# A change to a kernel

A Trainium2 kernel in Tile for eight cores. Each change is traced through the code before it is run; then its result is given, and at the end why.

## The inputs

From the reference program:

~~~python
D_MODEL = 1024
BATCH = 1
SEQ = 256
DEPTH = 2
GRID_W = 64
CTX_LEN = 256
HEAD_DIM = 64
ROPE_THETA = 10000.0
EPS = 1e-6
NEG_INF = -1e30
Q_BLOCK = 128
POOL_GROUPS = 4
POOL_GROUP_DIM = 64
POOL_DIM = POOL_GROUPS * POOL_GROUP_DIM
POOL_WINDOWS = (2, 4, 8, 16)
B_Q_HEADS = 12
B_KV_HEADS = 4
D_IN_EVEN = POOL_DIM + (B_Q_HEADS + 2 * B_KV_HEADS) * HEAD_DIM
D_MIX_EVEN = POOL_DIM + B_Q_HEADS * HEAD_DIM
C_Q_HEADS = 16
C_KV_HEADS = 4
WINDOW = 128
D_IN_ODD = (C_Q_HEADS + 2 * C_KV_HEADS) * HEAD_DIM
D_MIX_ODD = C_Q_HEADS * HEAD_DIM
PEER_HEADS = 8
PEER_NKEYS = 128
PEER_N_EXPERTS = PEER_NKEYS * PEER_NKEYS
PEER_DKEY = 256
PEER_TOPK = 16
PEER_CHUNK = 128
N_EVEN = (DEPTH + 1) // 2
N_ODD = DEPTH // 2
kernel_name = "hybrid_pool_gqa_swa_peer_dit"
_drawn_inputs = setup_float32
def setup_float32(seed: int = 0) -> dict:
    key = jax.random.key(0)
    ks = jax.random.split(key, 24)
    D = D_MODEL
    nrm = jax.random.normal
    f32 = jnp.float32
    return {
        "x": nrm(ks[0], (BATCH, SEQ, D), f32),
        "c": nrm(ks[1], (BATCH, D), f32),
        "ctx": nrm(ks[2], (BATCH, CTX_LEN, D), f32),
        "c_ctx": nrm(ks[3], (D,), f32),
        "ada_w": nrm(ks[4], (DEPTH, D, 6 * D), f32) * (0.5 * D ** -0.5),
        "ada_b": nrm(ks[5], (DEPTH, 6 * D), f32) * 0.02,
        "norm1_g": 1.0 + 0.05 * nrm(ks[6], (DEPTH, D), f32),
        "norm2_g": 1.0 + 0.05 * nrm(ks[7], (DEPTH, D), f32),
        "final_g": 1.0 + 0.05 * nrm(ks[8], (D,), f32),
        "e_w_in": nrm(ks[9], (N_EVEN, D, D_IN_EVEN), f32) * D ** -0.5,
        "e_q_norm_g": 1.0 + 0.05 * nrm(ks[10], (N_EVEN, HEAD_DIM), f32),
        "e_k_norm_g": 1.0 + 0.05 * nrm(ks[11], (N_EVEN, HEAD_DIM), f32),
        "e_pool_w": nrm(ks[12], (N_EVEN, POOL_GROUPS, POOL_GROUP_DIM, POOL_GROUP_DIM), f32) * POOL_GROUP_DIM ** -0.5,
        "e_pool_scale": 1.0 + 0.1 * nrm(ks[13], (N_EVEN, POOL_DIM), f32),
        "e_w_out": nrm(ks[14], (N_EVEN, D_MIX_EVEN, D), f32) * D_MIX_EVEN ** -0.5,
        "o_w_in": nrm(ks[15], (N_ODD, D, D_IN_ODD), f32) * D ** -0.5,
        "o_sink": nrm(ks[16], (N_ODD, C_Q_HEADS), f32) * 0.5,
        "o_w_out": nrm(ks[17], (N_ODD, D_MIX_ODD, D), f32) * D_MIX_ODD ** -0.5,
        "p_w_q": nrm(ks[18], (DEPTH, D, PEER_HEADS * PEER_DKEY), f32) * D ** -0.5,
        "p_keys1": nrm(ks[19], (DEPTH, PEER_NKEYS, PEER_DKEY // 2), f32) * (PEER_DKEY // 2) ** -0.5,
        "p_keys2": nrm(ks[20], (DEPTH, PEER_NKEYS, PEER_DKEY // 2), f32) * (PEER_DKEY // 2) ** -0.5,
        "p_u": nrm(ks[21], (DEPTH, PEER_N_EXPERTS, D), f32) * D ** -0.5,
        "p_v": nrm(ks[22], (DEPTH, PEER_N_EXPERTS, D), f32),
    }
def setup_float32(seed=0):
    import zlib
    import numpy as np
    out = dict(_drawn_inputs(seed))
    spreads = {}
    factors = {'e_q_norm_g': 3.848, 'e_k_norm_g': 4.708, 'o_sink': 32.169}
    for name, (base, spread) in spreads.items():
        noise = np.random.default_rng([zlib.crc32(name.encode()), seed]).standard_normal(out[name].shape)
        drawn = base * np.exp(spread * noise) if base else spread * noise
        out[name] = jnp.asarray(drawn.astype(out[name].dtype))
    for name, factor in factors.items():
        out[name] = (out[name] * factor).astype(out[name].dtype)
    return out
def setup_inputs():
    return {k: jnp.asarray(v).astype(jnp.bfloat16) for k, v in setup_float32(0).items()}
~~~

## The kernel

This version passes the check below. Parts that the changes do not touch are left out, as marked.

~~~python
import numpy as np
import ml_dtypes
from concourse import bass, mybir
F32 = mybir.dt.float32
F16 = mybir.dt.float16
BF = mybir.dt.bfloat16
U32 = mybir.dt.uint32
ALU = mybir.AluOpType
ACTF = mybir.ActivationFunctionType
AX = mybir.AxisListType
GROUPS = [list(range(8))]
ALL8 = ("core_a", "core_b", "hbm")
EPS = 1e-6
def input_shard_spec():
    return {
        "x": (None, ALL8, None),
        "ctx": (None, ALL8, None),
        "ada_w": (None, None, ALL8),
        "ada_b": (None, ALL8),
        "p_w_q": (None, None, ALL8),
        "p_u": (None, ALL8, None),
        "p_v": (None, ALL8, None),
    }
def _tables():
# ... lines 25 to 63 left out
    sel = np.tile(np.eye(16), (8, 1))
# ... lines 65 to 69 left out
    packi = np.tile(packi[None], (128, 1))
    return rope, perm, bones, pool, mask, onehot, sel, packi
def kernel(tc, ins, outs):
    nc = tc.nc
    V, S, T, G, SP = nc.vector, nc.scalar, nc.tensor, nc.gpsimd, nc.sync
    rope_n, perm_n, bones_n, pool_n, mask_n, onehot_n, sel_n, packi_n = _tables()
    bfn = ml_dtypes.bfloat16
    rope_d = nc.inline_tensor(rope_n.reshape(8, 128, 64), name="rope_c")
# ... lines 78 to 85 left out
    with ExitStack() as es:
        pool = es.enter_context(tc.tile_pool(name="sb", bufs=1))
        E_ = mybir.EngineType
        es.enter_context(tc.manual_schedule(engines={E_.PE, E_.Activation, E_.DVE, E_.SP}))
        psp = es.enter_context(tc.tile_pool(name="ps", bufs=8, space=bass.MemoryType.PSUM))
        def ps(shape, dt=F32):
            return psp.tile(shape, dt, name="bank", tag="bank")
        def sb(shape, dt, name, bufs=None, tag=None):
            return pool.tile(shape, dt, name=name, tag=tag or name, bufs=bufs or 1)
        def t4(shape, dt, name):
            return sb(shape, dt, name, tag="t4", bufs=8)
        def t2(shape, dt, name):
            return sb(shape, dt, name, tag="t2", bufs=8)
        def warm(n):
            j = ps([128, 256])
            for _ in range(n):
                T.matmul(j[:], identb, bfc[:], start=True, stop=True)
        def bc(ap, axis, n):
            a = ap.unsqueeze(axis)
            shp = list(a.shape)
            shp[axis] = n
            return a.to_broadcast(shp)
        def gate(dma, on):
            tc.add_manual_dep(dma.ins, on.ins.name,
                              mybir.DependencyInfo(mybir.DependencyClass.Sync, mybir.DependencyReason.DATA),
                              reason="pace the prefetch")
        def gather(*sets):
            outs_ = [o for _, os_ in sets for o in os_]
            with tc.collective(replica_groups=GROUPS, shared_outs=[o[:] for o in outs_], sems=len(sets)) as cc:
                tots = []
                for sem, (pairs, _) in zip(cc.sems, sets):
                    tot = 0
                    for kind, o, i, pat in pairs:
                        tot += cc.remote_dma_broadcast_einops(o, i, remote_sem=sem, **{kind: pat})
                    tots.append(tot)
                for sem, tot, (_, os_) in zip(cc.sems, tots, sets):
                    cc.wait_inc(sem, tot, acquire=[o[:] for o in os_])
        NATLOG = "natural_log_exp_and_others"
        cvec = sb([128, 2, 8], BF, "cvec")
        bfc = sb([128, 256], BF, "bfc")
        xin = t2([64, 1024], BF, "xin")
        def load_ada(l, on=None, small=None):
            t = sb([128, 8, 768], BF, f"ada{l}", tag="ab"[l] + "16")
            src = ins["ada_w"][l].rearrange("(p k) n -> p k n", k=8)
# ... lines 130 to 153 left out
        w_in = ins["e_w_in"][0].rearrange("(c p) n -> p c n", p=128)
        wk = sb([128, 8, 256], BF, "wk0", tag="w4", bufs=3)
        SP.dma_start(out=wk[:], in_=w_in[:, :, 1024:1280])
# ... lines 157 to 169 left out
        def ada_mm(p, w, j, k0_, k1_):
            for k in range(k0_, k1_):
                mm = T.matmul(p[:, j, :], w[:, k, 128 * j:128 * j + 128], silh[:, k, :], start=k == k0_, stop=k == k1_ - 1)
            return mm
        def ada_bias(l, src):
            own = sb([128, 6, 2], F32, f"mown{l}")
            return own, V.tensor_tensor(own[:], src[:], bc(vT[:, 32 + 6 * l:38 + 6 * l], 2, 2), ALU.add)
        def ada_send(l, own):
            al = sb([128, 8, 12], F32, f"mall{l}")
            gather(([("repeat", al[:], own[:].rearrange("p j s -> p (j s)"), "R p f -> S p R f")], [al]))
            return al
        def ada_mods(l, al):
            m = al[:].rearrange("p r (j s) -> p (r j) s", s=2).rearrange("p (m c) s -> p m c s", m=6)
            a1 = sb([128, 8, 2], F32, f"a1_{l}")
            a2 = sb([128, 8, 2], F32, f"a2_{l}")
            for a, mi, gi in ((a1, 1, 8 * l), (a2, 4, 16 + 8 * l)):
                V.scalar_tensor_tensor(a[:], m[:, mi], 1.0, bc(vT[:, gi:gi + 8], 2, 2), ALU.add, ALU.mult)
            return dict(sh1=m[:, 0], a1=a1[:], g1=m[:, 2], sh2=m[:, 3], a2=a2[:], g2=m[:, 5])
        def row_scale(sq, nt):
            p = ps([128, 64])
            for c in range(8):
                T.matmul(p[:, 0:nt], onesb, sq[:, c, 0:nt], start=c == 0, stop=c == 7)
            ln = sb([128, 64], F32, "nln")
            S.activation(ln[:, 0:nt], p[:, 0:nt], ACTF.Ln, bias=eps[:], scale=1.0 / 1024)
            rs = sb([128, 64], F32, "nrs")
            S.activation(rs[:, 0:nt], ln[:, 0:nt], ACTF.Exp, scale=-0.5)
            return rs
        def stats(t0, t1):
            sq = t2([128, 8, 64], BF, "nsq")
            S.activation(sq[:, :, 0:t1 - t0], xT[:, :, t0:t1], ACTF.Square)
            return row_scale(sq, t1 - t0)
# ... lines 201 to 223 left out
        V.tensor_tensor(mown[:], adap[3][:], mown[:], ALU.add)
        for h in range(2):
            SP.dma_start(out=vecsB[h:h + 1, :].rearrange("a (b d) -> a b d", b=2),
                         in_=(ins["e_q_norm_g"], ins["e_k_norm_g"])[h][:, :].unsqueeze(1).to_broadcast([1, 2, 64]))
        SP.dma_start(out=vecsB[2:4, :], in_=ins["e_pool_scale"][:, :].rearrange("l (c p) -> (l c) p", p=128))
        SP.dma_start(out=vecsB[4:12, :], in_=ins["final_g"][:].rearrange("(c p) -> c p", p=128))
        f32c = sb([128, 256], F32, "f32c")
        SP.dma_start(out=f32c[:], in_=f32c_d[:, :])
        permf, bonesf = f32c[:, 0:128], f32c[:, 128:256]
        pid = SP.partition_id()
        ropec = sb([128, 2, 32], F32, "ropec")
        SP.dma_start(out=ropec[:], in_=rope_d[bass.ds(pid, 1), :, :].rearrange("o p (a t) -> (o p) a t", a=2))
        wq = sb([128, 8, 768], BF, "wq0", tag="b16")
        for gp in range(2):
            for h in range(2):
                gate(SP.dma_start(out=wq[:, 4 * h:4 * h + 4, 384 * gp:384 * gp + 384],
                                  in_=w_in[:, 4 * h:4 * h + 4, 256 + 384 * gp:640 + 384 * gp]), own0)
        wu = sb([128, 8, 256], BF, "wu0", tag="w4", bufs=3)
        SP.dma_start(out=wu[:], in_=w_in[:, :, 0:256])
        wv = sb([128, 8, 256], BF, "wv0", tag="w4", bufs=3)
        al0 = ada_send(0, mown)
        def sv_(ap, nt):
            return ap.rearrange("p c (s t) -> p c s t", s=nt // 32)
        def norm_begin(a, b, nt, name):
            return dict(a=a, b=b, nt=nt, xa=t2([128, 8, 64], F32, "xa"), sq=t2([128, 8, 64], BF, "nsq"),
                        h=sb([128, 8, nt], F16, name, tag="hT"))
        def norm_part(n, t0, t1, fold=True):
            S.activation(n["sq"][:, :, t0:t1], xT[:, :, t0:t1], ACTF.Square)
            for s_ in range(t0 // 32, (t1 + 31) // 32):
                c0, c1 = max(t0, 32 * s_), min(t1, 32 * s_ + 32)
                V.tensor_tensor(n["xa"][:, :, c0:c1], xT[:, :, c0:c1], bc(n["a"][:, :, s_], 2, c1 - c0), ALU.mult)
        def norm_all(n, cs):
            nt = n["nt"]
            S.activation(n["sq"][:, cs, 0:nt], xT[:, cs, 0:nt], ACTF.Square)
            V.tensor_tensor(sv_(n["xa"][:, cs, 0:nt], nt), sv_(xT[:, cs, 0:nt], nt), bc(n["a"][:, cs, 0:nt // 32], 3, 32), ALU.mult)
        def norm_end(n, filler=lambda: None):
            nt, ns, xa, h, b = n["nt"], n["nt"] // 32, n["xa"], n["h"], n["b"]
            rs = row_scale(n["sq"], nt)
            extra = filler()
            for c0 in (0, 4):
                cs = slice(c0, c0 + 4)
                V.tensor_tensor(xa[:, cs, 0:nt], xa[:, cs, 0:nt], bc(rs[:, 0:nt], 1, 4), ALU.mult)
                n["last"] = V.tensor_tensor(sv_(h[:, cs], nt), sv_(xa[:, cs, 0:nt], nt), bc(b[:, cs, 0:ns], 3, 32), ALU.add)
            return h, extra
        def rope_begin(src, nch):
            p = ps([128, nch, 32])
            T.matmul(p[:], permf, src, start=True, stop=True)
            ra = t2([128, 10, 32], F32, "rope1")
            V.tensor_tensor(ra[:, 0:nch], src, bc(ropec[:, 0], 1, nch), ALU.mult)
            return p, ra
        def rope_mid(p, nch):
            rb = t2([128, 10, 32], F32, "rope2")
            V.tensor_tensor(rb[:, 0:nch], p[:], bc(ropec[:, 1], 1, nch), ALU.mult)
            return rb
        def rope_end(p, ra, nch, dst):
            rb = rope_mid(p, nch)
            return V.tensor_tensor(dst, ra[:, 0:nch], rb[:, 0:nch], ALU.add)
        def rope_apply(src, nch, dst):
            return rope_end(*rope_begin(src, nch), nch, dst)
        def load_u(l):
            raw = sb([128, 16, 1024], BF, f"rawU{l}", tag="big", bufs=2)
            UT = sb([128, 16, 8, 128], BF, f"UT{l}", tag="big", bufs=2)
            return raw, UT
        def load_u_piece(l, raw, k, on=None):
            d = SP.dma_start(out=raw[:, 2 * k:2 * k + 2, :],
                             in_=ins["p_u"][l, 256 * k:256 * k + 256, :].rearrange("(e p) d -> p e d", p=128))
            if on is not None:
                gate(d, on)
        def tr_pe(raw, e):
            up = ps([128, 8, 128], BF)
            for c in range(8):
                T.transpose(up[:, c, :], raw[:, e, 128 * c:128 * c + 128], identb)
            return up
        def tr_ev(UT, e, up, act):
            (S.copy if act else V.tensor_copy)(UT[:, e], up[:])
        def transpose_u(raw, UT, e, act):
            tr_ev(UT, e, tr_pe(raw, e), act)
        def load_v(l, on, k0_=0, k1_=8, Vt=None):
            if Vt is None:
                Vt = sb([128, 16, 1024], BF, f"Vt{l}", tag="big", bufs=2)
            for k in range(k0_, k1_):
                d = SP.dma_start(out=Vt[:, 2 * k:2 * k + 2, :],
                                 in_=ins["p_v"][l, 256 * k:256 * k + 256, :].rearrange("(e p) d -> p e d", p=128))
                gate(d, on)
            return Vt
        def load_pq(l, on=None):
            pwq = sb([128, 8, 256], BF, f"pwq{l}", tag="w4", bufs=3)
            kin = sb([128, 2, 128], BF, f"kin{l}", tag="kin")
            for d in (SP.dma_start(out=pwq[:], in_=ins["p_w_q"][l].rearrange("(c p) n -> p c n", p=128)),
                      SP.dma_start(out=kin[:, 0, :], in_=ins["p_keys1"][l]),
                      SP.dma_start(out=kin[:, 1, :], in_=ins["p_keys2"][l])):
                if on is not None:
                    gate(d, on)
            return pwq, kin
        def prep_keys(l, kin):
            kp = ps([128, 2, 128], BF)
            for h in range(2):
                T.transpose(kp[:, h, :], kin[:, h, :], identb)
            kT = sb([128, 2, 128], BF, f"kT{l}")
            V.tensor_copy(kT[:], kp[:])
            return kT
        def exchange_kv(kt, nv, cols):
            kv = t4([128, 8, 2, 64], F16, "kall")
            uvall = t4([128, 4, 512], F16, "uvall")
            gather(([("repeat", kv[:].rearrange("p r g t -> p r (g t)"), kt, "R p f -> S p R f")], [kv]))
            def send_v():
                gather(([("repeat", uvall[:, q, cols], nv[16 * q:16 * q + 16, :], "R p f -> S (R p) f") for q in range(4)], [uvall]))
            return kv, uvall, send_v
        def keyview(kall, par, gp, q0, q1):
            return kall[64 * par:64 * par + 64, :, gp, 16 * q0:16 * q1].rearrange("p r (q t) -> p q r t", t=16)
        mixT = sb([128, 8, 64], F16, "mixT")
        def out_proj(w, nt, g1, n, filler, ev):
            ns = nt // 32
            yps = []
            for c0 in (0, 4):
                yp = ps([128, 4, nt])
                for c in range(4):
                    for k in range(8):
                        T.matmul(yp[:, c, :], w[:, k, 128 * (c0 + c):128 * (c0 + c) + 128], mixT[:, k, 0:nt], start=k == 0, stop=k == 7)
                yps.append(yp)
            ups = filler()
            for c0 in (0, 4):
                yp = yps[c0 // 4]
                cs = slice(c0, c0 + 4)
                ty = t2([128, 4, 64], F32, "ty")
                V.tensor_tensor(sv_(ty[:, :, 0:nt], nt), sv_(yp[:], nt), bc(g1[:, cs, 0:ns], 3, 32), ALU.mult)
                V.tensor_tensor(xT[:, cs, 0:nt], xT[:, cs, 0:nt], ty[:, :, 0:nt], ALU.add)
                norm_all(n, cs)
                ev(c0, ups)
        def peer(l, NT, pwq, kT, UT, h2T, g2, hooks):
            C = NT // 16
            run = lambda k: hooks[k]() if k in hooks else None
            run2 = lambda k, x: hooks[k](x) if k in hooks else None
            h2 = [sb([128, 8, 4, NT], F16, "h2" + x, tag="h2" + x) for x in "ab"]
            gather(*[([("repeat", h2[i][:].rearrange("p r c t -> p r (c t)"), h2T[:, 4 * i:4 * i + 4, :].rearrange("p c t -> p (c t)"),
                        "R p f -> S p R f")], [h2[i]]) for i in range(2)])
            qT = t2([128, 2, C, 8, 16], F16, "qT")
            qps = [ps([128, 8, NT]) for _ in range(2)]
            for i in range(2):
                for h in range(2):
                    for c in range(4):
                        mm = T.matmul(qps[h][:], pwq[:, 4 * i + c, 128 * h:128 * h + 128], h2[i][:, :, c, :],
                                       start=i + c == 0, stop=i * c == 3)
                        qmm = mm if i + h + c == 0 else qmm
            late = hooks["late"]
            trA = [(e, hooks["tr"](e)) for e in late[:C // 2]]
            for h in range(2):
                qv = qps[h][:].rearrange("p r (c t) -> p c r t", t=16)
                if h:
                    S.copy(qT[:, h], qv)
                else:
                    V.tensor_copy(qT[:, h], qv)
            hooks["qmm"](qmm)
            for e, up in trA:
                tr_ev(UT, e, up, True)
            spk = t4([128, C, 2, 128], U32, "spk")
            for h in range(2):
                scp = ps([128, C, 128])
                for c in range(C):
                    T.matmul(scp[:, c, :], qT[:, h, c], kT[:, h, :], start=True, stop=True)
                V.scalar_tensor_tensor(spk[:, :, h, :], scp[:].bitcast(U32), 0xFFFFFF80, bc(iota1, 1, C), ALU.bitwise_and, ALU.bitwise_or)
            for e in late[C // 2:]:
                tr_ev(UT, e, hooks["tr"](e), True)
            A = sb([128, C, 16, 8, 16], F16, f"A{l}", tag="a16")
            def dense_pe(e):
                ap_ = ps([128, 8, NT])
                for c in range(8):
                    T.matmul(ap_[:], UT[:, e, c, :], h2[c // 4][:, :, c % 4, :], start=c == 0, stop=c == 7)
                return ap_
            def dense_act(e, ap_):
                S.activation(A[:, :, e], ap_[:].rearrange("p r (c t) -> p c r t", t=16), ACTF.Gelu)
            def dense(e):
                dense_act(e, dense_pe(e))
            n0, n1, ahead = (5, 7, (10, 12, 14, 15)) if C == 4 else (5, 7, (11, 16))
            aps = []
            for e in range(n0):
                aps.append(dense_pe(e))
                if C == 4:
                    dense_act(e, aps[e])
                run(("dense", e))
            v = sb([128, C, 2, 16], F32, "v16")
            spf = spk[:].bitcast(F32)
            for c, h in [(c, h) for h in range(2) for c in range(0, C, 2)]:
                tmps = [sb([128, 128], F32, "mrt", bufs=2) for _ in range(2)]
                for i in range(2):
                    V.max(v[:, c + i, h, 0:8], spf[:, c + i, h, :])
                for i in range(2):
                    V.match_replace(tmps[i][:], v[:, c + i, h, 0:8], spf[:, c + i, h, :], -3.0e38)
                for i in range(2):
                    V.max(v[:, c + i, h, 8:16], tmps[i][:])
# ... lines 414 to 429 left out
            L = sb([128, C, 48], F16, "L")
# ... lines 431 to 440 left out
            V.tensor_scalar(eu[:], v[:].bitcast(U32), 0x7F, None, ALU.bitwise_and)
            ex = (t4 if C == 4 else t2)([128, C, 2, 16, 16], F16, "ex")
            for h in range(2):
                G.tensor_copy(ex[:, :, h], bc(eu[:, :, h, :], 3, 16))
# ... lines 445 to 467 left out
            LT = t2([48, 8, C, 16], F16, "LT")
# ... lines 469 to 475 left out
            def outer(O1, O2, Gs, b, act):
                gp_ = ps([128, 4, 128])
                for k in range(4):
                    T.matmul(gp_[:, k, :], O2[:, :, 4 * b + k], O1[:, :, 4 * b + k], start=True, stop=True)
                (S.copy if act else V.tensor_copy)(Gs[:, :, 4 * b:4 * b + 4], gp_[:].rearrange("p k e -> p e k"))
            def send_g(Gs):
                Gr = t4([128, 8, 16, 16], F16, "Gr")
                gather(([("rearrange", Gr[:].rearrange("p r e t -> p r (e t)"), Gs[:].rearrange("p (s e) t -> p s (e t)", s=8),
                          "R p S f -> S p R f")], [Gr]))
                Grs.append(Gr)
            def expand(c, O1, O2):
                Gs = t4([128, 128, 16], F16, "Gs")
                for b in range(4):
                    outer(O1, O2, Gs, b, C == 4 or b % 2 == 0)
                send_g(Gs)
            def weigh(c):
                for e0 in range(0, 16, 16 if c else 4):
                    e_ = slice(e0, e0 + (16 if c else 4))
                    V.tensor_tensor(A[:, c, e_], A[:, c, e_], Grs[c][:].rearrange("p r e t -> p e r t")[:, e_], ALU.mult)
# ... lines 495 to 546 left out
            def finish_part(c, prs, k0_, k1_, between=lambda: None):
                ts = slice(16 * c, 16 * c + 16)
                tp = ps([128, 8, 16])
                per = 8 // len(prs)
                for k in range(k0_, k1_):
                    T.matmul(tp[:, k, :], prs[k // per][:, 128 * (k % per):128 * (k % per) + 128], selh, start=True, stop=True)
                ty = t2([128, 8, 16], F32, "pty")
                V.tensor_tensor(ty[:, k0_:k1_], tp[:, k0_:k1_], bc(g2[:, k0_:k1_, c // 2], 2, 16), ALU.mult)
                between()
                V.tensor_tensor(xT[:, k0_:k1_, ts], xT[:, k0_:k1_, ts], ty[:, k0_:k1_], ALU.add)
            prs_ = {}
            fin = lambda q: finish_part(q, prs_[q], 0, 8)
            for c in range(C):
# ... lines 560 to 565 left out
                for j, (c0, c1) in enumerate(blocks):
# ... lines 567 to 584 left out
                    elif not split and j == 1:
                        gather(([a2a(pr[0][:], po[0][:])], [pr[0]]))
            run("post_v")
            for j in range(C == 4, 2):
                finish_part(C - 1, prs_[C - 1], 4 * j, 4 * j + 4, lambda: run(("between", j)))
                run(("last", j))
        warm(14)
        m0 = ada_mods(0, al0)
        hT = sb([128, 8, 64], F16, "hT0", tag="hT")
        for c0 in (4, 0):
            cs = slice(c0, c0 + 4)
            V.tensor_tensor(sv_(xn[:, cs], 64), sv_(xn[:, cs], 64), bc(m0["a1"][:, cs], 3, 32), ALU.mult)
            V.tensor_tensor(sv_(hT[:, cs], 64), sv_(xn[:, cs], 64), bc(m0["sh1"][:, cs], 3, 32), ALU.add)
        kp_ = ps([128, 2, 64])
        for gp in range(2):
# ... lines 600 to 602 left out
        qp0, qp1 = ps([128, 3, 64]), ps([128, 3, 64])
        def q_proj(gp, i0, i1):
            p = (qp0, qp1)[gp]
            for i in range(i0, i1):
                for par in range(2):
                    for c in range(8):
                        T.matmul(p[64 * par:64 * par + 64, i, :], wqv[:, c, gp, par, i, :], hT[:, c, :], start=c == 0, stop=c == 7)
# ... lines 610 to 613 left out
        def norm_ss(p, i0, i1):
            S.activation(qsq[:, i0:i1], p[:], ACTF.Square)
            ss = ps([128, (i1 - i0) * 64])
            T.matmul(ss[:], bonesf, fl(qsq, i0, i1), start=True, stop=True)
            return ss
        def norm_fin(p, ss, i0, i1, gcol):
            S.activation(fl(qkrs, i0, i1), ss[:], ACTF.Ln, bias=eps[:], scale=1.0 / 64)
            S.activation(fl(qkrs, i0, i1), fl(qkrs, i0, i1), ACTF.Exp, scale=-0.5)
            V.scalar_tensor_tensor(qn[:, i0:i1], p[:], vT[:, gcol:gcol + 1], qkrs[:, i0:i1], ALU.mult, ALU.mult)
        vB_ps = ps([128, 12], BF)
        T.transpose(vB_ps[:], vecsB[:], identb[0:12, 0:12])
        V.tensor_copy(vT[:, 44:56], vB_ps[:])
        q_proj(0, 0, 1)
        kss = norm_ss(kp_, 6, 8)
        q_proj(0, 1, 3)
        norm_fin(kp_, kss, 6, 8, 45)
        k0 = sb([128, 2, 2, 32], F16, "k0")
        k0i = rope_apply(qn[:, 6:8, 0:32], 2, k0[:, :, 0])
        V.tensor_copy(k0[:, :, 1], qn[:, 6:8, 32:64])
        uv = sb([64, 512], F16, "uv")
        kall, uvall, send_v = exchange_kv(k0[:].rearrange("p g s t -> p (g s t)"), uv, slice(0, 512))
        qk = sb([128, 2, 6, 32], F16, "qk")
        uvp = ps([64, 512])
        def uv_proj(j):
            for c in range(8):
                T.matmul(uvp[:, 256 * j:256 * j + 256], hT[:, c, :], (wu, wv)[j][:, c, :], start=c == 0, stop=c == 7)
        q_proj(1, 0, 3)
        qss0 = norm_ss(qp0, 0, 3)
        qss1 = norm_ss(qp1, 3, 6)
        uv_proj(0)
        norm_fin(qp0, qss0, 0, 3, 44)
        ro0 = rope_begin(qn[:, 0:3, 0:32], 3)
        norm_fin(qp1, qss1, 3, 6, 44)
        rope_end(*ro0, 3, qk[:, 0, 0:3])
        V.tensor_copy(qk[:, 1, 0:3], qn[:, 0:3, 32:64])
        rope_apply(qn[:, 3:6, 0:32], 3, qk[:, 0, 3:6])
        V.tensor_copy(qk[:, 1, 3:6], qn[:, 3:6, 32:64])
        gate(SP.dma_start(out=wv[:], in_=w_in[:, :, 1280:1536]), k0i)
        f16c = sb([128, 144], F16, "f16c")
        SP.dma_start(out=f16c[:], in_=f16c_d[:, :])
        identh, selh = f16c[:, 0:128], f16c[:, 128:144]
        wout = sb([128, 8, 1024], BF, "wout0", tag="c16")
        SP.dma_start(out=wout[:, 0:2, :], in_=ins["e_w_out"][0][0:256, :].rearrange("(c p) n -> p c n", p=128))
        rawU, UT = load_u(0)
        load_u_piece(0, rawU, 0, k0i)
        poolc = sb([128, 2, 4, 32], F16, "poolc")
        SP.dma_start(out=poolc[:], in_=pool_d[bass.ds(pid, 1), :, :].rearrange("o p (q g t) -> (o p) q g t", q=2, g=4))
        for par in range(2):
            SP.dma_start(out=poolw[64 * par:64 * par + 64, :, 64 * par:64 * par + 64],
                         in_=ins["e_pool_w"][0].rearrange("(gp par) c d -> par c gp d", par=2)[par])
        pwq0 = sb([128, 8, 256], BF, "pwq0", tag="w4", bufs=3)
        kin0 = sb([128, 2, 128], BF, "kin0", tag="kin")
        packi = sb([128, 240], U32, "packi")
        iota1, candpos = packi[:, 0:128], packi[:, 128:240]
        w_out = ins["e_w_out"][0]
        def load_wout(g):
            gp, par = g // 2, g % 2
            return SP.dma_start(out=wout[64 * par:64 * par + 64, 2 + 3 * gp:5 + 3 * gp, :],
                                in_=w_out[256 + 192 * g:448 + 192 * g, :].rearrange("(i d) n -> d i n", d=64))
        for g in range(4):
            load_wout(g)
        def load_rest(on):
            for k in (1, 2, 3):
                load_u_piece(0, rawU, k, on)
            SP.dma_start(out=kin0[:, 0, :], in_=ins["p_keys1"][0])
            SP.dma_start(out=kin0[:, 1, :], in_=ins["p_keys2"][0])
            SP.dma_start(out=pwq0[:], in_=ins["p_w_q"][0].rearrange("(c p) n -> p c n", p=128))
            for k in (4, 5):
                load_u_piece(0, rawU, k)
        Pms, sps, scs = [], [], []
        for g in range(4):
            gp, par = g // 2, g % 2
            rows = slice(64 * par, 64 * par + 64)
            if gp == 0:
                scs.append(ps([96, 2, 256]))
            sl_ = ps([96, 512])
            T.matmul(sl_[:], qk[rows, 0, 3 * gp:3 * gp + 3, :], keyview(kall, par, gp, 0, 4), start=True, stop=True)
            T.matmul(scs[par][:, gp, :], qk[rows, 1, 3 * gp:3 * gp + 3, :], keyview(kall, par, gp, 2, 4), start=True, stop=True)
            sps.append((sl_[:], scs[par][:, gp, :]))
            Pms.append(t2([96, 768], F16, "Pm"))
        uv_proj(1)
        up0 = tr_pe(rawU, 0)
        sm = sb([96, 4, 8], F32, "sm")
        smg = sm[:].rearrange("p a (h par s) -> p a h par s", h=2, par=2)
        def neg(ap0, ap1):
            V.tensor_scalar(ap1, ap0, -0.125, None, ALU.mult)
        def lat_max(g):
            V.reduce_max(sm[:, 0, 2 * g:2 * g + 1], sps[g][0], axis=AX.X)
        def ctx_max(par):
            V.reduce_max(smg[:, 0, :, par, 1], scs[par][:], axis=AX.X)
        lat_max(0)
        lat_max(1)
        neg(smg[:, 0, 0, :, 0], smg[:, 1, 0, :, 0])
        for par in range(2):
            ctx_max(par)
            neg(smg[:, 0, :, par, 1], smg[:, 1, :, par, 1])
        lat_max(2)
        lat_max(3)
        neg(smg[:, 0, 1, :, 0], smg[:, 1, 1, :, 0])
        warm(4)
        up1 = tr_pe(rawU, 1)
        warm(8)
        for g, s in ((0, 0), (1, 0), (0, 1), (None, None), (1, 1), (2, 0), (2, 1), (3, 0), (3, 1)):
            if g is None:
                load_rest(S.copy(uv[:], uvp[:]))
                send_v()
                continue
            i = 2 * g + s
            S.activation(Pms[g][:, 512 * s:768 if s else 512], sps[g][s], ACTF.Exp,
                         bias=sm[:, 1, i:i + 1], scale=0.125, accum_out=sm[:, 2, i:i + 1])
        def attn_norm(g):
            V.reciprocal(sm[:, 3, 2 * g:2 * g + 2], sm[:, 2, 2 * g:2 * g + 2])
            for s in range(2):
                pm = Pms[g][:, 512 * s:768 if s else 512]
                V.tensor_scalar(pm, pm, sm[:, 3, 2 * g + s:2 * g + s + 1], None, ALU.mult)
        def attn_T(g):
            tp = ps([128, 6, 96], F16)
            for k in range(6):
                T.transpose(tp[:, k, :], Pms[g][:, 128 * k:128 * k + 128], identh[0:96, 0:96])
            return tp
        def attn_PT(tp, act):
            PT = t2([128, 6, 128], F16, "PT")
            (S.copy if act else V.tensor_copy)(PT[:, :, 0:96], tp[:])
            return PT
        def attn_PV(g, PT):
            gp, par = g // 2, g % 2
            rows = slice(64 * par, 64 * par + 64)
            vc = slice(256 + 64 * g, 320 + 64 * g)
            for k in range(4):
                T.matmul(po0[gp][rows, 0:96], uvall[:, k, vc], PT[:, k, 0:96], start=k == 0, stop=k == 3)
            for k in range(2):
                T.matmul(po0[gp][rows, 96:192], uvall[:, 2 + k, vc], PT[:, 4 + k, 0:96], start=k == 0, stop=k == 1)
        def mix_evac(gp, act):
            src = po0[gp][:].rearrange("p (s i t) -> p s i t", s=2, i=3)
            for s in range(2):
                (S.copy if act else V.tensor_copy)(mixT[:, 2 + 3 * gp:5 + 3 * gp, 32 * s:32 * s + 32], src[:, s])
        attn_norm(0)
        attn_norm(1)
        tp0 = attn_T(0)
        PT0 = attn_PT(tp0, False)
        warm(2)
        tp1 = attn_T(1)
        attn_norm(2)
        PT1 = attn_PT(tp1, False)
        pp = ps([128, 2, 64])
        for g in range(4):
# ... lines 760 to 764 left out
        pT = sb([128, 2, 64], F16, "pT")
        S.copy(pT[:], pp[:])
        attn_norm(3)
        po0 = [ps([128, 192]) for _ in range(2)]
        tp2 = attn_T(2)
        PT2 = attn_PT(tp2, True)
        attn_PV(0, PT0)
        attn_PV(1, PT1)
        tp3 = attn_T(3)
        PT3 = attn_PT(tp3, False)
        pm_ = ps([128, 2, 64])
        for gp in range(2):
            T.matmul(pm_[:, gp, :], poolw[:, gp, :], pT[:, gp, :], start=True, stop=True)
        V.tensor_tensor(mixT[:, 0:2, :], pm_[:], bc(vT[:, 46:48], 2, 64), ALU.mult)
        attn_PV(2, PT2)
        tr_ev(UT, 0, up0, True)
        attn_PV(3, PT3)
        mix_evac(0, True)
        mix_evac(1, False)
        tr_ev(UT, 1, up1, True)
        n2 = norm_begin(m0["a2"], m0["sh2"], 64, "h2T")
        def ev0(c0, ups):
            if c0:
                for i in (0, 1):
                    tr_ev(UT, 2 + i, ups[i], False)
        out_proj(wout, 64, m0["g1"], n2, lambda: [tr_pe(rawU, e) for e in (2, 3)], ev0)
        h2T, side = norm_end(n2, lambda: [tr_pe(rawU, e) for e in (4, 5, 6)])
        load_u_piece(0, rawU, 6, n2["last"])
        load_u_piece(0, rawU, 7, n2["last"])
        SP.dma_start(out=packi[:], in_=packi_d[:, :])
        for e, up in zip((4, 5, 6), side):
            tr_ev(UT, e, up, True)
        kT0 = prep_keys(0, kin0)
        for e in range(7, 12):
            transpose_u(rawU, UT, e, e % 2 == 0)
        st = {}
        def after_q0(qmm):
            st["ada"] = load_ada(1, qmm)
            st["V0"] = load_v(0, qmm)
            maskc = sb([32, 256], BF, "maskc")
            SP.dma_start(out=maskc[:], in_=mask_d[bass.ds(pid, 1), :, :].rearrange("o p k -> (o p) k"))
            onehc = sb([32, 128], BF, "onehc")
            SP.dma_start(out=onehc[:], in_=oneh_d[:, :])
            sinkb = sb([128, 4], BF, "sinkb")
            for i in range(4):
                SP.dma_start(out=sinkb[32 * i:32 * i + 32, :],
                             in_=ins["o_sink"][:, :].rearrange("o (g i) -> o i g", i=4)[:, i, :].to_broadcast([32, 4]))
            st["attn1"] = maskc, onehc, sinkb
        def ada1_pe(j):
            def go():
                if j == 0:
                    st["adap"] = ps([128, 6, 2])
                ada_mm(st["adap"], st["ada"], j, 0, 8)
                if j == 5:
                    st["adac"] = sb([128, 6, 2], F32, "adac")
                    S.copy(st["adac"][:], st["adap"][:])
            return go
        def ada1():
            own, mm = ada_bias(1, st["adac"])
            st["al1"] = ada_send(1, own)
            load_w1(mm)
        def load_w1(mm):
            w_in1 = ins["o_w_in"][0].rearrange("(c p) n -> p c n", p=128)
            wk1 = sb([128, 8, 256], BF, "wk1", tag="w4", bufs=3)
            gate(SP.dma_start(out=wk1[:], in_=w_in1[:, :, 1024:1280]), mm)
            wq1 = sb([128, 8, 1024], BF, "wq1", tag="c16")
            for h in range(4):
                gate(SP.dma_start(out=wq1[:, 2 * h:2 * h + 2, :], in_=w_in1[:, 2 * h:2 * h + 2, 0:1024]), mm)
            wv1 = sb([128, 8, 256], BF, "wv1", tag="w4", bufs=3)
            gate(SP.dma_start(out=wv1[:], in_=w_in1[:, :, 1280:1536]), mm)
            st["w1"] = wq1, wk1, wv1
            st["raw1"] = sb([128, 16, 1024], BF, "rawU1", tag="big", bufs=2)
        def load_1():
            go = [lambda mm, k=k: load_u_piece(1, st["raw1"], k, mm) for k in range(8)]
            def wout_piece(i):
                def f(mm):
                    if i == 0:
                        st["wout1"] = sb([128, 8, 1024], BF, "wout1", tag="b16")
                    gp, par = i // 2, i % 2
                    g = 2 * gp + par
                    gate(SP.dma_start(out=st["wout1"][64 * par:64 * par + 64, 4 * gp:4 * gp + 4, :],
                                      in_=ins["o_w_out"][0, 256 * g:256 * g + 256, :].rearrange("(i d) n -> d i n", d=64)), mm)
                return f
            def pq(mm):
                st["pq1"] = load_pq(1, mm)
            return go + [wout_piece(i) for i in range(4)] + [pq]
        def prep1():
            st["m1"] = ada_mods(1, st["al1"])
            sinkf = sb([128, 4], F32, "sinkf")
            V.tensor_copy(sinkf[:], st["attn1"][2][:])
            st["sinkf"] = sinkf
        def tr1(e, act):
            transpose_u(st["raw1"], st["UT1"], e, act)
        def norm1_part(s_, t0, t1, cs=slice(0, 8)):
            m, n = st["m1"], st["n1"]
            S.activation(n["sq"][:, cs, t0:t1], xT[:, cs, t0:t1], ACTF.Square)
            V.tensor_tensor(n["xa"][:, cs, t0:t1], xT[:, cs, t0:t1], bc(m["a1"][:, cs, s_], 2, t1 - t0), ALU.mult)
        def norm1_end(s_, filler=lambda: None):
            n, ts = st["n1"], slice(32 * s_, 32 * s_ + 32)
            rs = row_scale(n["sq"][:, :, ts], 32)
            filler()
            V.tensor_tensor(n["xa"][:, :, ts], n["xa"][:, :, ts], bc(rs[:, 0:32], 1, 8), ALU.mult)
            V.tensor_tensor(n["h"][:, :, ts], n["xa"][:, :, ts], bc(st["m1"]["sh1"][:, :, s_], 2, 32), ALU.add)
        def k1_proj(s_):
            p = ps([128, 2, 32])
            for gp in range(2):
                for c in range(8):
                    T.matmul(p[:, gp, :], st["w1"][1][:, c, 128 * gp:128 * gp + 128], st["n1"]["h"][:, c, 32 * s_:32 * s_ + 32],
                             start=c == 0, stop=c == 7)
            return p
        def v1_proj():
            p = ps([64, 256])
            for c in range(8):
                T.matmul(p[:], st["n1"]["h"][:, c, :], st["w1"][2][:, c, :], start=c == 0, stop=c == 7)
            return p
# ... lines 880 to 891 left out
        def exchange1(s_):
            kx = t4([128, 8, 2, 32], F16, "kall")
            gather(([("repeat", kx[:].rearrange("p r g t -> p r (g t)"), st["k1"][:, s_].rearrange("p g t -> p (g t)"),
                      "R p f -> S p R f")], [kx]))
            return kx
        def exchange_v1(v1):
            vx = t4([128, 4, 256], F16, "uvall")
            gather(([("repeat", vx[:, q, :], v1[16 * q:16 * q + 16, :], "R p f -> S (R p) f") for q in range(4)], [vx]))
            return vx
        def lat_begin(fin, mm):
            fin(1)
            st["n1"] = dict(xa=t2([128, 8, 64], F32, "xa"), sq=t2([128, 8, 64], BF, "nsq"), h=sb([128, 8, 64], F16, "hT1", tag="hT"))
            norm1_part(0, 0, 32)
        def lat_k():
            st["k1"] = sb([128, 2, 2, 32], F16, "k1", tag="k0")
            V.tensor_copy(st["qk1f"][:, 8:10], k1_proj(0)[:])
        def lat_rope_q(gp):
            if gp == 0:
                st["qk1"] = sb([128, 8, 32], F16, "qk1", tag="qk")
            rope_apply(st["qk1f"][:, 4 * gp:4 * gp + 4], 4, st["qk1"][:, 4 * gp:4 * gp + 4])
        def lat_rope_q1(between):
            p, ra = rope_begin(st["qk1f"][:, 4:8], 4)
            yield
            rb = rope_mid(p, 4)
            between()
            V.tensor_tensor(st["qk1"][:, 4:8], ra[:, 0:4], rb[:, 0:4], ALU.add)
            yield
        def ctx_begin(fin, mm):
            fin(2)
            norm1_part(1, 32, 48)
        def key1(kx, g):
            gp, par = g // 2, g % 2
            return kx[64 * par:64 * par + 64, :, gp, :].rearrange("p r (q t) -> p q r t", t=16)
        def after_v():
            st["UT1"] = sb([128, 16, 8, 128], BF, "UT1", tag="big", bufs=2)
            st["qk1f"] = t2([128, 10, 32], F32, "qk1f")
            lat_k()
            q1_proj(0, 0, 3)
            src = st["qk1f"][:, 8:10]
            p, ra = rope_begin(src, 2)
            rb = rope_mid(p, 2)
            st["rk"] = lambda: V.tensor_tensor(st["k1"][:, 0], ra[:, 0:2], rb[:, 0:2], ALU.add)
        def lat_mask(g):
            maskc, onehc, _ = st["attn1"]
            sp = ps([128, 512])
            T.matmul(sp[:, 0:256], onehc[:], maskc[:], start=True, stop=False)
            st["sp"].append(sp)
        def lat_scores(g):
            gp, par = g // 2, g % 2
            T.matmul(st["sp"][g][:, 0:256], st["qk1"][64 * par:64 * par + 64, 4 * gp:4 * gp + 4, :], key1(st["kl"], g), start=False, stop=True)
        vh = {}
        at = lambda g, f: vh.setdefault(("vmm", g // 32, g % 32), []).append(f)
        for i, f in enumerate(load_1()):
            at(7 * i, lambda fin, mm, f=f: f(mm))
        at(32 + 24, lambda fin, mm: fin(0))
        at(64 + 24, lat_begin)
        at(64 + 30, lambda fin, mm: norm1_end(0))
        at(96 + 24, ctx_begin)
        peer(0, 64, pwq0, kT0, UT, h2T, m0["g2"],
             {"qmm": after_q0, "mid": ada1, "V": lambda: st["V0"],
              "prep": prep1, "late": (12, 13, 14, 15), "post_v": after_v, "tr": lambda e: tr_pe(rawU, e), **vh,
              ("between", 1): lambda: st["rk"](),
              ("last", 0): lambda: norm1_part(1, 48, 64, slice(0, 4)),
              ("last", 1): lambda: norm1_part(1, 48, 64, slice(4, 8)),
              **{("dense", j + 1): ada1_pe(j) for j in range(6)}})
        rawU1, UT1, m1, sinkf = st["raw1"], st["UT1"], st["m1"], st["sinkf"]
        st["kl"] = exchange1(0)
        q1_proj(0, 3, 4)
        sps = st["sp"] = []
        for g in (0, 1):
            lat_mask(g)
        q1_proj(1, 0, 1)
        def beside_stats():
            lat_rope_q(0)
            q1_proj(1, 1, 4)
            for g in (0, 1):
                lat_scores(g)
            for g in (2, 3):
                lat_mask(g)
# ... lines 971 to 975 left out
        k1p = k1_proj(1)
        S.copy(st["k1"][:, 1], k1p[:])
        kc = exchange1(1)
        next(rq)
# ... lines 980 to 993 left out
        ups = [tr_pe(rawU1, e) for e in (2, 3)]
# ... lines 995 to 1017 left out
        def attn1_norm(g):
            V.tensor_tensor(sm[:, 6, g:g + 1], sm[:, 4, g:g + 1], sm[:, 5, g:g + 1], ALU.add)
            V.reciprocal(sm[:, 6, g:g + 1], sm[:, 6, g:g + 1])
            V.tensor_scalar(Pms[g][:], Pms[g][:], sm[:, 6, g:g + 1], None, ALU.mult)
        def attn1_T(g):
            tp = ps([128, 4, 128], F16)
            for k in range(4):
                T.transpose(tp[:, k, :], Pms[g][:, 128 * k:128 * k + 128], identh)
            return tp
        def attn1_PT(tp, act):
            PT = t2([128, 6, 128], F16, "PT")
            (S.copy if act else V.tensor_copy)(PT[:, 0:4, :], tp[:])
            return PT
        def attn1_PV(g, PT):
            gp, par = g // 2, g % 2
            rows = slice(64 * par, 64 * par + 64)
            vc = slice(64 * g, 64 * g + 64)
            for k in range(4):
                T.matmul(po1[gp][rows, :], vx[:, k, vc], PT[:, k, :], start=k == 0, stop=k == 3)
        def mix1(gp, act):
            (S.copy if act else V.tensor_copy)(mixT[:, 4 * gp:4 * gp + 4, 0:32], po1[gp][:].rearrange("p (i t) -> p i t", t=32))
# ... lines 1039 to 1063 left out
        n2 = norm_begin(m1["a2"], m1["sh2"], 32, "h2T1")
        def ev1(c0, ups):
            if c0:
                for i in (0, 1):
                    tr_ev(UT1, 6 + i, ups[i], False)
        out_proj(st["wout1"], 32, m1["g1"], n2, lambda: [tr_pe(rawU1, e) for e in (6, 7)], ev1)
        h2T1, side = norm_end(n2, lambda: [tr_pe(rawU1, e) for e in (8, 9)])
        for e, up in zip((8, 9), side):
# ... lines 1072 to 1076 left out
        def after_q1(qmm):
            st["V1"] = load_v(1, qmm, 0, 4)
        oall = t4([128, 2, 1024], BF, "oall")
        out_st = {}
        def emit_sq(q, k0_, k1_):
            if k0_ == 0:
                out_st[q] = dict(sq=t2([128, 8, 64], BF, "nsq"), xn=t2([128, 8, 16], F16, "xn"), op=[])
            ts = slice(16 * q, 16 * q + 16)
            sq, xn = out_st[q]["sq"], out_st[q]["xn"]
            S.activation(sq[:, k0_:k1_, 0:16], xT[:, k0_:k1_, ts], ACTF.Square)
            V.tensor_tensor(xn[:, k0_:k1_], xT[:, k0_:k1_, ts], bc(vT[:, 48 + k0_:48 + k1_], 2, 16), ALU.mult)
        def emit_tr(q, h):
            op = ps([16, 4, 128], F16)
            for c in range(4):
                T.transpose(op[:, c, :], out_st[q]["xn"][:, 4 * h + c, :], identh)
            out_st[q]["op"].append(op)
        def emit_rs(q):
            sq = out_st[q]["sq"]
            p = ps([16, 1])
            for c in range(8):
                T.matmul(p[:], sq[:, c, 0:16], onesb[:, 0:1], start=c == 0, stop=c == 7)
            rs = sb([16, 2], F32, "ors", bufs=2)
            S.activation(rs[:, 0:1], p[:], ACTF.Ln, bias=eps[0:16], scale=1.0 / 1024)
            S.activation(rs[:, 1:2], rs[:, 0:1], ACTF.Exp, scale=-0.5)
            out_st[q]["rs"] = rs
        def emit_row(q):
            rs, ops = out_st[q]["rs"], out_st[q]["op"]
            orow = t2([16, 1024], BF, "orow")
            for h in range(2):
                V.tensor_scalar(orow[:, 512 * h:512 * h + 512], ops[h][:].rearrange("t c p -> t (c p)"), rs[:, 1:2], None, ALU.mult)
            out_st[q]["row"] = orow
        def emit_out(q):
            gather(([("repeat", oall[:, q, :], out_st[q]["row"][:], "R p f -> S (R p) f")], [oall[:, q, :]]))
            SP.dma_start(out=outs[0][0].rearrange("(r q t) d -> q r t d", q=2, t=16)[q], in_=oall[:, q, :])
        def out0(fin, mm):
            fin(0)
            emit_sq(0, 0, 8)
        def last0():
            emit_sq(1, 0, 4)
            emit_tr(1, 0)
        def out1():
            emit_sq(1, 4, 8)
            emit_rs(1)
            emit_tr(1, 1)
            emit_row(1)
            emit_out(1)
        def mid0(fin, mm):
            emit_rs(0)
            emit_tr(0, 0)
        def end0(fin, mm):
            emit_tr(0, 1)
            emit_row(0)
# ... lines 1129 to 1136 left out
~~~

## The check

Each version is built for the chip and then run in the instruction-level simulator with its race detector on. The run must end, and the outputs must be finite and agree with the reference within bounds. A version can fail by a data race, a semaphore race, a deadlock, NaN or inf, wrong values, a read of memory that it has not written, or a refusal by the build. The simulator fills memory that was never written with NaN and refuses most reads of bytes that still belong to an earlier tile. Tile gives a tile its slot at its first write; tiles of one tag take their slots in the order in which the code first writes them, while other ready work may be reordered; a deadlock over slots is found when the kernel is built. The race detector takes semaphore waits and drains, with what follows from them, as order. Queue order serves between TensorE's matmuls and transposes, except in the row-tile case below; on another engine it does not order a compute instruction's write after an earlier compute instruction's read, whatever the distance. It also counts as data races, when nothing orders them, two engines on one PSUM bank and 32-partition quadrant, reads included; two matmuls from different row tiles of one tiling mode into one bank and quadrant; and two Pool instructions in which different Q7 cores both read or both write the same 16 partitions, the cores being counted from each operand's start partition. A wait on an engine's compute instruction covers its earlier compute instructions. Most reads of SBUF or PSUM bytes last written under another tensor's name are refused, padding included.

## Change 1, to the kernel above

~~~diff
--- before.py
+++ after.py
@@ -230,16 +230,16 @@
         f32c = sb([128, 256], F32, "f32c")
         SP.dma_start(out=f32c[:], in_=f32c_d[:, :])
         permf, bonesf = f32c[:, 0:128], f32c[:, 128:256]
-        pid = SP.partition_id()
-        ropec = sb([128, 2, 32], F32, "ropec")
-        SP.dma_start(out=ropec[:], in_=rope_d[bass.ds(pid, 1), :, :].rearrange("o p (a t) -> (o p) a t", a=2))
         wq = sb([128, 8, 768], BF, "wq0", tag="b16")
         for gp in range(2):
             for h in range(2):
                 gate(SP.dma_start(out=wq[:, 4 * h:4 * h + 4, 384 * gp:384 * gp + 384],
                                   in_=w_in[:, 4 * h:4 * h + 4, 256 + 384 * gp:640 + 384 * gp]), own0)
         wu = sb([128, 8, 256], BF, "wu0", tag="w4", bufs=3)
-        SP.dma_start(out=wu[:], in_=w_in[:, :, 0:256])
+        pid = SP.partition_id()
+        ropec = sb([128, 2, 32], F32, "ropec")
+        SP.dma_start(out=ropec[:], in_=rope_d[bass.ds(pid, 1), :, :].rearrange("o p (a t) -> (o p) a t", a=2))
+        SP.dma_start(out=wu[:, 0:4, :], in_=w_in[:, 0:4, 0:256])
         wv = sb([128, 8, 256], BF, "wv0", tag="w4", bufs=3)
         al0 = ada_send(0, mown)
         def sv_(ap, nt):
@@ -382,7 +382,9 @@
                 for c in range(C):
                     T.matmul(scp[:, c, :], qT[:, h, c], kT[:, h, :], start=True, stop=True)
                 V.scalar_tensor_tensor(spk[:, :, h, :], scp[:].bitcast(U32), 0xFFFFFF80, bc(iota1, 1, C), ALU.bitwise_and, ALU.bitwise_or)
-            for e in late[C // 2:]:
+            rest = list(late[C // 2:])
+            while len(rest) > (5 if C == 4 else 0):
+                e = rest.pop(0)
                 tr_ev(UT, e, hooks["tr"](e), True)
             A = sb([128, C, 16, 8, 16], F16, f"A{l}", tag="a16")
             def dense_pe(e):
@@ -401,6 +403,9 @@
                 if C == 4:
                     dense_act(e, aps[e])
                 run(("dense", e))
+                if rest:
+                    x = rest.pop(0)
+                    tr_ev(UT, x, hooks["tr"](x), True)
             v = sb([128, C, 2, 16], F32, "v16")
             spf = spk[:].bitcast(F32)
             for c, h in [(c, h) for h in range(2) for c in range(0, C, 2)]:
@@ -623,13 +628,13 @@
         vB_ps = ps([128, 12], BF)
         T.transpose(vB_ps[:], vecsB[:], identb[0:12, 0:12])
         V.tensor_copy(vT[:, 44:56], vB_ps[:])
-        q_proj(0, 0, 1)
         kss = norm_ss(kp_, 6, 8)
-        q_proj(0, 1, 3)
+        warm(4)
         norm_fin(kp_, kss, 6, 8, 45)
         k0 = sb([128, 2, 2, 32], F16, "k0")
         k0i = rope_apply(qn[:, 6:8, 0:32], 2, k0[:, :, 0])
         V.tensor_copy(k0[:, :, 1], qn[:, 6:8, 32:64])
+        gate(SP.dma_start(out=wu[:, 4:8, :], in_=w_in[:, 4:8, 0:256]), k0i)
         uv = sb([64, 512], F16, "uv")
         kall, uvall, send_v = exchange_kv(k0[:].rearrange("p g s t -> p (g s t)"), uv, slice(0, 512))
         qk = sb([128, 2, 6, 32], F16, "qk")
@@ -637,6 +642,7 @@
         def uv_proj(j):
             for c in range(8):
                 T.matmul(uvp[:, 256 * j:256 * j + 256], hT[:, c, :], (wu, wv)[j][:, c, :], start=c == 0, stop=c == 7)
+        q_proj(0, 0, 3)
         q_proj(1, 0, 3)
         qss0 = norm_ss(qp0, 0, 3)
         qss1 = norm_ss(qp1, 3, 6)
@@ -648,14 +654,13 @@
         V.tensor_copy(qk[:, 1, 0:3], qn[:, 0:3, 32:64])
         rope_apply(qn[:, 3:6, 0:32], 3, qk[:, 0, 3:6])
         V.tensor_copy(qk[:, 1, 3:6], qn[:, 3:6, 32:64])
-        gate(SP.dma_start(out=wv[:], in_=w_in[:, :, 1280:1536]), k0i)
+        SP.dma_start(out=wv[:], in_=w_in[:, :, 1280:1536])
         f16c = sb([128, 144], F16, "f16c")
         SP.dma_start(out=f16c[:], in_=f16c_d[:, :])
         identh, selh = f16c[:, 0:128], f16c[:, 128:144]
         wout = sb([128, 8, 1024], BF, "wout0", tag="c16")
         SP.dma_start(out=wout[:, 0:2, :], in_=ins["e_w_out"][0][0:256, :].rearrange("(c p) n -> p c n", p=128))
         rawU, UT = load_u(0)
-        load_u_piece(0, rawU, 0, k0i)
         poolc = sb([128, 2, 4, 32], F16, "poolc")
         SP.dma_start(out=poolc[:], in_=pool_d[bass.ds(pid, 1), :, :].rearrange("o p (q g t) -> (o p) q g t", q=2, g=4))
         for par in range(2):
@@ -670,16 +675,17 @@
             gp, par = g // 2, g % 2
             return SP.dma_start(out=wout[64 * par:64 * par + 64, 2 + 3 * gp:5 + 3 * gp, :],
                                 in_=w_out[256 + 192 * g:448 + 192 * g, :].rearrange("(i d) n -> d i n", d=64))
-        for g in range(4):
-            load_wout(g)
+        load_wout(0)
         def load_rest(on):
-            for k in (1, 2, 3):
-                load_u_piece(0, rawU, k, on)
+            gate(load_wout(1), on)
+            load_wout(2)
+            load_wout(3)
+            for k in (0, 1, 2):
+                load_u_piece(0, rawU, k)
             SP.dma_start(out=kin0[:, 0, :], in_=ins["p_keys1"][0])
             SP.dma_start(out=kin0[:, 1, :], in_=ins["p_keys2"][0])
             SP.dma_start(out=pwq0[:], in_=ins["p_w_q"][0].rearrange("(c p) n -> p c n", p=128))
-            for k in (4, 5):
-                load_u_piece(0, rawU, k)
+            load_u_piece(0, rawU, 3)
         Pms, sps, scs = [], [], []
         for g in range(4):
             gp, par = g // 2, g % 2
@@ -692,7 +698,8 @@
             sps.append((sl_[:], scs[par][:, gp, :]))
             Pms.append(t2([96, 768], F16, "Pm"))
         uv_proj(1)
-        up0 = tr_pe(rawU, 0)
+        load_rest(S.copy(uv[:], uvp[:]))
+        send_v()
         sm = sb([96, 4, 8], F32, "sm")
         smg = sm[:].rearrange("p a (h par s) -> p a h par s", h=2, par=2)
         def neg(ap0, ap1):
@@ -710,14 +717,8 @@
         lat_max(2)
         lat_max(3)
         neg(smg[:, 0, 1, :, 0], smg[:, 1, 1, :, 0])
-        warm(4)
-        up1 = tr_pe(rawU, 1)
-        warm(8)
-        for g, s in ((0, 0), (1, 0), (0, 1), (None, None), (1, 1), (2, 0), (2, 1), (3, 0), (3, 1)):
-            if g is None:
-                load_rest(S.copy(uv[:], uvp[:]))
-                send_v()
-                continue
+        warm(16)
+        for g, s in ((0, 0), (1, 0), (0, 1), (1, 1), (2, 0), (2, 1), (3, 0), (3, 1)):
             i = 2 * g + s
             S.activation(Pms[g][:, 512 * s:768 if s else 512], sps[g][s], ACTF.Exp,
                          bias=sm[:, 1, i:i + 1], scale=0.125, accum_out=sm[:, 2, i:i + 1])
@@ -777,25 +778,25 @@
             T.matmul(pm_[:, gp, :], poolw[:, gp, :], pT[:, gp, :], start=True, stop=True)
         V.tensor_tensor(mixT[:, 0:2, :], pm_[:], bc(vT[:, 46:48], 2, 64), ALU.mult)
         attn_PV(2, PT2)
-        tr_ev(UT, 0, up0, True)
         attn_PV(3, PT3)
         mix_evac(0, True)
         mix_evac(1, False)
-        tr_ev(UT, 1, up1, True)
         n2 = norm_begin(m0["a2"], m0["sh2"], 64, "h2T")
         def ev0(c0, ups):
             if c0:
                 for i in (0, 1):
-                    tr_ev(UT, 2 + i, ups[i], False)
-        out_proj(wout, 64, m0["g1"], n2, lambda: [tr_pe(rawU, e) for e in (2, 3)], ev0)
-        h2T, side = norm_end(n2, lambda: [tr_pe(rawU, e) for e in (4, 5, 6)])
+                    tr_ev(UT, i, ups[i], False)
+        out_proj(wout, 64, m0["g1"], n2, lambda: [tr_pe(rawU, e) for e in (0, 1)], ev0)
+        h2T, side = norm_end(n2, lambda: [tr_pe(rawU, e) for e in (2, 3, 4)])
+        load_u_piece(0, rawU, 4, n2["last"])
+        load_u_piece(0, rawU, 5, n2["last"])
         load_u_piece(0, rawU, 6, n2["last"])
         load_u_piece(0, rawU, 7, n2["last"])
         SP.dma_start(out=packi[:], in_=packi_d[:, :])
-        for e, up in zip((4, 5, 6), side):
+        for e, up in zip((2, 3, 4), side):
             tr_ev(UT, e, up, True)
         kT0 = prep_keys(0, kin0)
-        for e in range(7, 12):
+        for e in range(5, 8):
             transpose_u(rawU, UT, e, e % 2 == 0)
         st = {}
         def after_q0(qmm):
@@ -949,7 +950,7 @@
         at(96 + 24, ctx_begin)
         peer(0, 64, pwq0, kT0, UT, h2T, m0["g2"],
              {"qmm": after_q0, "mid": ada1, "V": lambda: st["V0"],
-              "prep": prep1, "late": (12, 13, 14, 15), "post_v": after_v, "tr": lambda e: tr_pe(rawU, e), **vh,
+              "prep": prep1, "late": (8, 9, 10, 11, 12, 13, 14, 15), "post_v": after_v, "tr": lambda e: tr_pe(rawU, e), **vh,
               ("between", 1): lambda: st["rk"](),
               ("last", 0): lambda: norm1_part(1, 48, 64, slice(0, 4)),
               ("last", 1): lambda: norm1_part(1, 48, 64, slice(4, 8)),
~~~

### Trace

1. The diff, in order.
 - `pid` and the `ropec` load move behind the four gated `wq` DMAs. The `wu` load keeps chunks 0:4 there.
 - `peer`: the late transposes become a list `rest`, drained partly before and partly inside the dense loop. Touches `UT`, rawU and tag "bank".
 - K path: `q_proj(0, ...)` moves behind the k rope, `warm(4)` is added, and `wu[:, 4:8, :]` is loaded gated on `k0i`.
 - `wv` loses its gate. U piece 0, `load_wout(1..3)` and pieces 1 to 5 move.
 - `load_rest` and `send_v` run right after `uv_proj(1)`. `up0` and `up1` disappear, and the warms merge into `warm(16)`.
 - Transposes renumber: 0,1 in `out_proj`; 2,3,4 in `norm_end`; 5 to 7 after; `late` = 8..15.

2. `pid` and `ropec`. Is either used between the old place and the new one? Only the `wq` DMAs sit between, and they use neither. The first printed reader of `ropec` is `rope_begin`, called far below, and `pool_d[bass.ds(pid, 1)...]` is later still. The SP queue now reaches `ropec` after the gates on `own0`, a DVE add that needs nothing from `ropec`. No cycle.

3. `wu`. Who writes chunks 4:8 before `uv_proj(0)` reads `wu[:, c, :]` for c=0..7? The new `gate(SP.dma_start(out=wu[:, 4:8, :], in_=w_in[:, 4:8, 0:256]), k0i)` stands above `uv_proj(0)`, under the same tile. The two halves cover 0..3 and 4..7, matching shapes [128,4,256]. Tag w4 (3 slots) keeps first writes wk0, wu0, wv0, pwq0; pwq0 takes wk0's slot once the k projection has read it.

4. Can the gate lock SP? `k0i` is the DVE add at the end of `rope_apply(qn[:, 6:8, 0:32], ...)`. It needs `kp_`, `kss`, `vT[:, 45]`, `permf` and `ropec`, all loaded by DMAs earlier on SP. On TensorE the order is vB transpose, kss matmul, `warm(4)`, rope matmul, then `q_proj`. None of those before the rope waits for the second half of `wu`. `wv`, now ungated, simply queues behind it.

5. Moved `q_proj(0, 0, 3)`. It writes `qp0` columns i=0..2, still before `norm_ss(qp0, 0, 3)`. In the old order `norm_fin(kp_, ...)` touched `kp_`, `kss`, `qn[:, 6:8]` and `qkrs`, none from `qp0`. The live banks around it are `kp_`, `kss`, the warm bank and the rope bank: under eight.

6. `load_rest(S.copy(uv[:], uvp[:]))` directly after `uv_proj(1)`. `kin0`, `pwq0` and `load_wout` are all defined above it. ScalarE's copy waits for `uv_proj(1)`, which waits for `wv` and for the score matmuls ahead of it on TensorE. Those need `kall` and `qk`. SP's next gated DMA, `load_wout(1)`, waits for that copy, and nothing in the copy's chain is queued behind it on SP: f16c, wout 0:2, poolc, poolw and `load_wout(0)` precede it and serve later readers. `wout` stays fully written: rows for g=0, then 1, 2, 3, before `out_proj`.

7. `send_v` earlier: does `uvall` lose its slot order? Tag t4 first writes remain kall, then uvall. `uv` is written by the copy just above. The gather's order relative to the kall gather is unchanged, the same on every core.

8. PSUM during scores: four `sl_`, two `scs`, one `uvp` make 7; `warm(16)` is the eighth or reuses `uvp`. The two held banks `up0` and `up1` are gone, so pressure falls. The transposes `tp0` and `tp1` follow as `uvp` and scores drain, and neither drain needs them.

9. U pieces against transposes. Loads: 0,1,2 and 3 in `load_rest`, then 4,5,6,7 gated on `n2["last"]`. Transposes e use piece e//2. First: e=0,1 use piece 0. Middle: e=4 uses 2, e=5 uses 2, e=6,7 use 3. Last: e=14,15 use 7. Every piece is issued above its first reader. `n2["last"]` is the DVE add in `norm_end`, whose row scale precedes the filler transposes 2,3,4; those need pieces 1 and 2, loaded without it.

10. `UT` coverage, C=4. In `ev0`: 0,1. `side`: 2,3,4. `range(5, 8)`: 5,6,7. `trA` = late[:2]: 8,9. `rest` = [10..15], length 6; the while runs once (10), leaving five. Dense trips e=0: 11; e=1: 12; e=2: 13; e=3: 14; e=4: 15. Dense 0..4 read UT 0..4, already evacuated; dense 5 onward follows all. For C=2 the while empties the list as the old loop did.

11. Does `x` clobber anything? `aps.append(dense_pe(e))`, `dense_act(e, aps[e])` and `run(("dense", e))` use e, and x is separate.

12. Slot of V0. Tag big has 2 slots: rawU0, UT0, then V0. `load_v(0, qmm)` is written in `hooks["qmm"]`, and rawU0 is now read until transpose 15, after dense 4. SP stalls there. Does TensorE need anything behind that stall before transpose 15? Hooks `("dense", 1..4)` run `ada_mm` on `st["ada"]`, whose load is issued before `load_v`. maskc, onehc and sinkb serve later code. h2's gathers were issued before. No cycle; V0 merely arrives later.

13. Banks in the dense loop. `adap` lives from dense 1's hook to dense 6's copy, and dense and transpose banks alternate, each freed by ScalarE in the same order. Would a strict rotation meet `adap` at its eighth successor, dense 5? The slots come from a free pool: the earlier `up0`, held past more than eight first writes, with `tp2` needed before its evacuation, could not have been built under rotation. At most a handful are live.

14. Engine legality: `tr_ev(UT, x, ..., True)` is a ScalarE copy from PSUM to SBUF, BF to BF, legal per the Trainium skill's PSUM page. Tiles live together keep separate banks, and ScalarE's copy waits for TensorE's transposes into the same tile.

15. Weighing: the riskiest new access is rawU0 read through transpose 15 while V0 waits for its slot. It is closed by `st["ada"] = load_ada(1, qmm)` standing ahead of `load_v` on SP. No fault was found; the forecast is a pass, with the left-out lines of the dense remainder as the remaining doubt.

Verdict before the run: it passes the check (chance of passing: 86 in 100).

### Result

The version passed the check.

## Why change 1 passed

A near version read memory that it had not written, or went out of bounds:

~~~text
concourse.bass_interp.WorkerFailure: Worker process crashed during simulation: 1 (exit code 1), 2 (exit code 1), 3 (exit code 1), 4 (exit code 1), 5 (exit code 1), 6 (exit code 1), 7 (exit code 1), 8 (exit code 1)
Worker 1 raised RuntimeError: Attempt to read data for sbuf tensor wu0_237 (id: 28) accessed memory that's uninitialized
(The other workers' errors are in this exception's `raised`, and on stderr.)
~~~

From that version to this one:

~~~diff
--- before.py
+++ after.py
@@ -635,4 +635,5 @@
         k0i = rope_apply(qn[:, 6:8, 0:32], 2, k0[:, :, 0])
         V.tensor_copy(k0[:, :, 1], qn[:, 6:8, 32:64])
+        gate(SP.dma_start(out=wu[:, 4:8, :], in_=w_in[:, 4:8, 0:256]), k0i)
         uv = sb([64, 512], F16, "uv")
         kall, uvall, send_v = exchange_kv(k0[:].rearrange("p g s t -> p (g s t)"), uv, slice(0, 512))
@@ -654,5 +655,4 @@
         rope_apply(qn[:, 3:6, 0:32], 3, qk[:, 0, 3:6])
         V.tensor_copy(qk[:, 1, 3:6], qn[:, 3:6, 32:64])
-        gate(SP.dma_start(out=wu[:, 4:8, :], in_=w_in[:, 4:8, 0:256]), k0i)
         SP.dma_start(out=wv[:], in_=w_in[:, :, 1280:1536])
         f16c = sb([128, 144], F16, "f16c")
~~~

The place that the near version shows can break is `wu`. The change cuts its load in two: `SP.dma_start(out=wu[:, 0:4, :], ...)` stays early, and chunks 4:8 come from a second DMA gated on `k0i`. `uv_proj(0)` reads `wu[:, c, :]` for c from 0 to 7.

Tile takes its dependencies from the order in which the code traces the accesses, so a read traced before a write cannot wait for that write. What keeps the version right is that `gate(SP.dma_start(out=wu[:, 4:8, :], in_=w_in[:, 4:8, 0:256]), k0i)` stands just after the k rope and the `k0[:, :, 1]` copy, above `uv_proj(0)`. The matmuls for c = 4 to 7 therefore wait for it.

The near version had that same line after the last `qk` copy, below `uv_proj(0)`. Its run stopped with "Attempt to read data for sbuf tensor wu0_237 (id: 28) accessed memory that's uninitialized". The only difference between the versions is that line's place, so the cause is pinned. The reader is likely the c = 4 matmul of `uv_proj(0)`; the message names the tensor but not the instruction.

`wv` may stay below, because its reader, `uv_proj(1)`, comes later still. The deciding rule, that a read needs its bytes written earlier, comes from the message and the check.

On a chip. No chip run of this version is shown, and a pass in the simulator leaves that open.

The trace in hindsight. The forecast was right. Step 3 decided it: it asked who writes chunks 4:8 before `uv_proj(0)` and found the gated DMA "above `uv_proj(0)`, under the same tile". Step 4 rightly concluded that the new gate does not lock SP, but its words "all loaded by DMAs earlier on SP" are false as written: `kp_` and `kss` are TensorE results in PSUM, and `vT[:, 45]` is reached through the transpose of `vecsB`; only `permf` and `ropec` are loaded directly. Step 10's recount holds: `rest` starts with six entries, one is drained by the while, and five by dense trips 0 to 4.

Step 15 weighs the risks by judgement: it names "the riskiest new access" as rawU0 read while V0 waits, which this run bore out as safe, while the one failure shown is at the `wu` load that step 3 had checked.

Step 13 inferred a free pool of banks from the earlier kernel rather than from a printed rule; this run settles that these banks build without deadlock. The remaining doubt about the left-out dense remainder is settled for the simulator alone.

To carry over. When one load is split and part of it is moved later, check that every part is still written in the code above the first read of its slice, because a read traced ahead of its DMA gets no wait on it.
